# A change to a kernel

A Trainium2 kernel in Tile. Each change is traced through the code before it is run; then its result is given, and at the end why.

## The inputs

From the reference program:

~~~python
D_MODEL = 1024
BATCH = 1
SEQ = 1024
DEPTH = 1
HEAD_DIM = 64
HEADS_PER_GROUP = 8
DILATED_GROUPS = ((128, 1), (512, 4), (2048, 16))
N_ATTN_HEADS = HEADS_PER_GROUP * len(DILATED_GROUPS)
ATTN_QKV_WIDTH = N_ATTN_HEADS * HEAD_DIM
ATTN_OUT_WIDTH = HEADS_PER_GROUP * HEAD_DIM
N_FOURIER_GROUPS = 4
FOURIER_GROUP_DIM = 128
FOURIER_WIDTH = N_FOURIER_GROUPS * FOURIER_GROUP_DIM
D_FF = 4 * D_MODEL
NUM_BUCKETS = 32
REL_MAX_DISTANCE = 1024
Q_OFF = 0
K_OFF = Q_OFF + ATTN_QKV_WIDTH
V_OFF = K_OFF + ATTN_QKV_WIDTH
F_OFF = V_OFF + ATTN_QKV_WIDTH
GA_OFF = F_OFF + FOURIER_WIDTH
GF_OFF = GA_OFF + D_MODEL
IN_WIDTH = GF_OFF + D_MODEL
DEEPNORM_ALPHA = (2 * DEPTH) ** 0.25
DEEPNORM_BETA = (8 * DEPTH) ** -0.25
LN_EPS = 1e-5
NEG_INF = -1e30
kernel_name = "hybrid_fourier_dilated_attn_encoder"
_drawn_inputs = setup_inputs
def setup_inputs(seed: int = 0) -> dict:
    key = jax.random.key(seed)
    ks = jax.random.split(key, 16)
    f32 = jnp.float32
    nrm = lambda k, shape, scale: jax.random.normal(k, shape, f32) * scale
    return {
        "x": nrm(ks[0], (BATCH, SEQ, D_MODEL), 1.0),
        "rel_bias": nrm(ks[1], (NUM_BUCKETS, N_ATTN_HEADS), 0.1),
        "w_in": nrm(ks[2], (DEPTH, D_MODEL, IN_WIDTH), D_MODEL ** -0.5),
        "w_fourier_out": nrm(ks[3], (DEPTH, FOURIER_WIDTH, D_MODEL), DEEPNORM_BETA * FOURIER_WIDTH ** -0.5),
        "w_attn_out": nrm(ks[4], (DEPTH, ATTN_OUT_WIDTH, D_MODEL), DEEPNORM_BETA * ATTN_OUT_WIDTH ** -0.5),
        "w_out": nrm(ks[5], (DEPTH, D_MODEL, D_MODEL), DEEPNORM_BETA * D_MODEL ** -0.5),
        "ln1_g": 1.0 + nrm(ks[6], (DEPTH, D_MODEL), 0.02),
        "ln1_b": nrm(ks[7], (DEPTH, D_MODEL), 0.02),
        "w_up": nrm(ks[8], (DEPTH, D_MODEL, D_FF), D_MODEL ** -0.5),
        "b_up": nrm(ks[9], (DEPTH, D_FF), 0.02),
        "w_down": nrm(ks[10], (DEPTH, D_FF, D_MODEL), DEEPNORM_BETA * D_FF ** -0.5),
        "b_down": nrm(ks[11], (DEPTH, D_MODEL), 0.02),
        "ln2_g": 1.0 + nrm(ks[12], (DEPTH, D_MODEL), 0.02),
        "ln2_b": nrm(ks[13], (DEPTH, D_MODEL), 0.02),
    }
def setup_inputs(seed=0):
    import zlib
    import numpy as np
    out = dict(_drawn_inputs(seed))
    spreads = {}
    factors = {'rel_bias': 8.0,
     'w_attn_out': 3.436,
     'ln1_b': 2.766,
     'b_up': 4.658,
     'b_down': 3.946,
     'ln2_g': 2.889,
     'ln2_b': 2.747}
    for name, (base, spread) in spreads.items():
        noise = np.random.default_rng([zlib.crc32(name.encode()), seed]).standard_normal(out[name].shape)
        drawn = base * np.exp(spread * noise) if base else spread * noise
        out[name] = __import__('jax').numpy.asarray(drawn.astype(out[name].dtype))
    for name, factor in factors.items():
        out[name] = (out[name] * factor).astype(out[name].dtype)
    return out
~~~

## The kernel

This version passes the check below. Parts that the changes do not touch are left out, as marked.

~~~python
import math
from contextlib import ExitStack
import numpy as np
import concourse.bass as bass
import concourse.tile as tile
from concourse import mybir
from concourse.masks import make_identity
from concourse._compat import with_exitstack
F32 = mybir.dt.float32
F32R = mybir.dt.float32r
AF = mybir.ActivationFunctionType
ALU = mybir.AluOpType
D = 1024
NEG = -1e30
ALPHA = 2 ** 0.25
EPS = 1e-5
QK_SCALE = 0.125
NE = 1024
E_OFF = (0, 384, 768)
PB = {"mm": 3, "s": 2, "pt": 2, "o": 1}
BANKS = ("mm", "mm", "mm", "s", "s", "pt", "pt", "o")
@with_exitstack
def tile_hybrid_layer(ctx, tc, a, out):
    nc = tc.nc
    const = ctx.enter_context(tc.tile_pool(name="const", bufs=1))
    ring = ctx.enter_context(tc.tile_pool(name="ring", bufs=1))
    dram = ctx.enter_context(tc.tile_pool(name="dram", bufs=1, space=bass.MemoryType.DRAM))
    psum = ctx.enter_context(tc.tile_pool(name="psum", bufs=1, space=bass.MemoryType.PSUM))
    serial = [0]
    def nm(s):
        serial[0] += 1
        return f"{s}_{serial[0]}"
    def T(tag, bufs, cols):
        def make(shape, dt=F32, name=tag):
            assert math.prod(shape[1:]) <= cols, (tag, shape)
            return ring.tile(shape, dt, tag=tag, bufs=bufs, name=nm(name))
        return make
    U = T("U", 31, 1032)
    wr = T("wr", 3, 1028)
    wh = T("wh", 5, 1024)
    wl = T("wl", 5, 1024)
    half = T("S", 8, 512)
    tmp = T("PT", 6, 514)
    def ps(tag):
        return psum.tile([128, 512], F32, tag=tag, bufs=PB[tag], name=nm("p" + tag))
    def split(src, h, l):
        nc.scalar.copy(h, src)
        nc.vector.tensor_tensor(l, src, h.bitcast(F32), op=ALU.subtract)
    def weights(src, shape):
        r = wr(shape)
        nc.sync.dma_start(r, src)
        h, l = wh(shape, F32R), wl(shape, F32R)
        split(r, h, l)
        return h, l
    def mm3(o, lh, ll, rh, rl, first, last):
        nc.tensor.matmul(o, lh, rh, start=first, stop=False)
        nc.tensor.matmul(o, lh, rl, start=False, stop=False)
        nc.tensor.matmul(o, ll, rh, start=False, stop=last)
    zero = const.tile([128, 1], F32, name="zero")
    nc.vector.memset(zero, 0.0)
    eps = const.tile([128, 1], F32, name="eps")
    nc.vector.memset(eps, EPS)
    warm = const.tile([128, 1], F32, name="warm")
    nc.scalar.copy(warm, zero)
    ident = const.tile([128, 128], F32, name="ident")
    make_identity(nc, ident)
    xh, xl = [], []
    def v_cols(g, t):
        if g == 0:
            return slice(64 + 128 * t, 192 + 128 * t)
        if g == 1:
            r, b = divmod(t, 2)
            return slice(512 * b + r, 512 * b + r + 509, 4)
        return slice(t, t + 1017, 8)
    def v_lhs(g, t, k):
        if g == 0 and t == 7:
            return xeh[:, k, :], xel[:, k, :]
        c = v_cols(g, t)
        return xh[k][:, c], xl[k][:, c]
    def v_alloc():
        return [U([128, 2, 512], name="v") for _ in range(4)]
    V = {0: v_alloc()}
    xTk = a["xT"].rearrange("(k p) n -> p k n", p=128)
    accs = [ps(t) for t in BANKS]
    vw = {}
    for k in range(8):
        x = wr([128, 1024])
        xh.append(U([128, 1024], F32R, "xh"))
        xl.append(U([128, 1024], F32R, "xl"))
        if k == 0:
            w0 = tmp([128, 512]), tmp([128, 512])
            for c in range(2):
                s = slice(512 * c, 512 * c + 512)
                nc.sync.dma_start(x[:, s], a["xT"][0:128, s])
                nc.sync.dma_start(w0[c], a["wv"][0, 0, :, c])
                split(x[:, s], xh[0][:, s], xl[0][:, s])
                vw[c] = tmp([128, 512], F32R), tmp([128, 512], F32R)
                split(w0[c], *vw[c])
            xeh, xel = U([128, 8, 128], F32R, "xe"), U([128, 8, 128], F32R, "xe")
            xer = wr([128, 8, 128])
            nc.sync.dma_start(xer[:, :, 0:64], xTk[:, :, 960:1024])
            nc.sync.dma_start(xer[:, :, 64:128], xTk[:, :, 0:64])
            split(xer, xeh, xel)
        else:
            nc.sync.dma_start(x, a["xT"][128 * k:128 * k + 128])
            split(x, xh[k], xl[k])
            if k % 2 == 0:
                w = weights(a["wv"][0, k // 2], [128, 2, 512])
                for c in range(2):
                    vw[k + c] = w[0][:, c], w[1][:, c]
        for t in range(8):
            mm3(accs[t], *v_lhs(0, t, k), *vw[k], k == 0, k == 7)
    for t in range(8):
        (nc.vector.tensor_copy if t % 2 else nc.scalar.copy)(V[0][t // 2][:, t % 2], accs[t])
    def values(g):
        V[g] = v_alloc()
        w = [weights(a["wv"][g, u], [128, 2, 512]) for u in range(4)]
        for t in range(8):
            p = ps("mm")
            for k in range(8):
                mm3(p, *v_lhs(g, t, k), w[k // 2][0][:, k % 2], w[k // 2][1][:, k % 2], k == 0, k == 7)
            (nc.vector.tensor_copy if t % 2 else nc.scalar.copy)(V[g][t // 2][:, t % 2], p)
    bd = dram.tile([24, NE], F32, name="bd")
    chan = const.tile([128, 129], F32, name="chan")
    def bias_rows():
        nc.sync.dma_start(chan, a["chan"])
        rb = const.tile([33, 24], F32, name="rb")
        nc.vector.memset(rb[32:33], NEG)
        nc.sync.dma_start(rb[0:32], a["rel_bias"])
        e = wr([33, NE])
        nc.sync.dma_start(e, a["onehot"])
        rows = U([24, NE])
        for c in range(2):
            p = ps("pt")
            nc.tensor.matmul(p[0:24], rb, e[:, 512 * c:512 * c + 512], start=True, stop=True)
            nc.vector.tensor_copy(rows[:, 512 * c:512 * c + 512], p[0:24])
        nc.sync.dma_start(bd, rows)
    def bias_tile(g, hp):
        n = 128 if g == 2 else 256
        b = tmp([128, 2, 256], name="bias")
        for hh in range(2):
            off = bd.offset + (8 * g + 2 * hp + hh) * NE + E_OFF[g]
            nc.sync.dma_start(b[:, hh, :n], bass.AP(tensor=bd.tensor, offset=off, ap=[[1, 128], [1, n]]))
        return b
    od = dram.tile([3, 4, 128, 1024], F32, name="od")
    sd = dram.tile([3, 4, 4, 1024], F32, name="sd")
    def project(g, hp):
        qk = []
        for i in range(2):
            w = weights(a["wqk"][g, hp, i], [128, 8, 128])
            t = U([128, 1024], name="qk")
            for c in range(2):
                p = ps("mm")
                for k in range(8):
                    mm3(p, w[0][:, k], w[1][:, k], xh[k][:, 512 * c:512 * c + 512],
                        xl[k][:, 512 * c:512 * c + 512], k == 0, k == 7)
                if g == 0:
                    o, v = t[:, 512 * c:512 * c + 512], p
                elif g == 1:
                    o = t.rearrange("p (r j) -> p r j", r=4)[:, :, 128 * c:128 * c + 128]
                    v = p.rearrange("p (j r) -> p r j", r=4)
                else:
                    o = t.rearrange("p (a n) -> p a n", a=8)[:, :, 64 * c:64 * c + 64]
                    v = p.rearrange("p (n a) -> p a n", a=8)
                if i == 0:
                    nc.scalar.mul(o, v, QK_SCALE)
                else:
                    nc.scalar.copy(o, v)
# ... lines 169 to 183 left out
    def attention(g, hp, q, k, bias):
        st = const.tile([128, 2, 2, 8], F32, tag="st", bufs=2, name=nm("st"))
# ... lines 186 to 209 left out
        acc = {}
# ... lines 211 to 214 left out
                p = ps("pt")
# ... lines 216 to 269 left out
        p = ps("pt")
# ... lines 271 to 273 left out
        for kh in range(4):
# ... lines 275 to 282 left out
            else:
                nc.scalar.dma_start(dst.rearrange("(q a n) -> a q n", q=4, a=8),
                                    rows.rearrange("a (q n) -> a q n", q=4))
    def proj_half(w, c, tag="mm"):
        p = ps(tag)
        for k in range(8):
            mm3(p, w[0][:, k], w[1][:, k], xh[k][:, 512 * c:512 * c + 512], xl[k][:, 512 * c:512 * c + 512],
                k == 0, k == 7)
        return p
    def gates(name, d, make):
        w = weights(a[name][d], [128, 8, 128])
        g = []
        for c in range(2):
            p = proj_half(w, c)
            s = make([128, 512], name="gate")
            nc.scalar.activation(s, p, AF.Sigmoid)
            g.append(s)
        return g
    def fourier_weights(dh):
        wa, wb, we = (wr([128, 2, 512]) for _ in range(3))
# ... lines 303 to 306 left out
        nc.vector.tensor_tensor(we, wa, wb, op=ALU.add)
        nc.vector.tensor_tensor(wb, wa, wb, op=ALU.subtract)
        w4 = {}
        for key, src in (("e", we), ("o", wb)):
# ... lines 311 to 319 left out
    todo = [(g, hp) for g in range(3) for hp in range(4)]
    cur = project(0, 0)
    bias_rows()
    for i, (g, hp) in enumerate(todo):
        bias = bias_tile(g, hp)
# ... lines 325 to 332 left out
    ad = dram.tile([3, 8, 1024], F32, name="ad")
# ... lines 334 to 342 left out
        def token(t, g):
            return t.rearrange("p (r j) -> p j r", r=(1, 4, 8)[g])
        def group(t, g):
            return t.rearrange("p (j r) -> p j r", r=(1, 4, 8)[g])
# ... lines 347 to 392 left out
            p = ps(("pt", "s")[d % 2])
# ... lines 394 to 401 left out
    mid = ps("mm")
# ... lines 403 to 411 left out
    def table(name, i, n):
        r = wr([128, 2, n])
        nc.sync.dma_start(r, a[name][i])
        h, l = U([128, 2, n], F32R, name), U([128, 2, n], F32R, name)
        nc.scalar.copy(h, r)
        nc.gpsimd.tensor_tensor(l, r, h.bitcast(F32), op=ALU.subtract)
        tables[name].append((h, l))
    accs = [ps(t) for t in ("s", "s", "pt", "pt", "o", "mm", "mm", "mm")]
    for k in range(8):
# ... lines 421 to 431 left out
        for t in range(4):
            s = slice(128 * t, 128 * t + 128)
            mm3(accs[t][:, :260], eh[:, 0, s], el[:, 0, s], ch[:, :260], cl[:, :260], k == 0, k == 7)
        for t in range(4):
            s = slice(128 * t, 128 * t + 128)
            mm3(accs[4 + t][:, :256], eh[:, 1, s], el[:, 1, s], ch[:, 260:], cl[:, 260:], k == 0, k == 7)
        if k % 2:
            table(*(("cos", 0, 514), ("cos", 1, 514), ("sin", 0, 512), ("sin", 1, 512))[k // 2])
# ... lines 440 to 442 left out
    a4h = const.tile([128, 4, 4], F32R, name="a4h")
    a4l = const.tile([128, 4, 4], F32R, name="a4l")
    for t in range(4):
        split(accs[t][:, 4:260], abh[t // 2][:, t % 2, 0:256], abl[t // 2][:, t % 2, 0:256])
        split(accs[t][:, 0:4], a4h[:, t], a4l[:, t])
    for t in range(4):
        split(accs[4 + t][:, :256], abh[t // 2][:, t % 2, 256:512], abl[t // 2][:, t % 2, 256:512])
    CC = ((0, 258), (258, 514))
    pth, ptl = U([128, 2, 514], F32R, "pth"), U([128, 2, 514], F32R, "ptl")
    qth, qtl = U([128, 2, 512], F32R, "qth"), U([128, 2, 512], F32R, "qtl")
    p4 = tmp([128, 514], F32R, "p4")
    nc.vector.tensor_copy(p4, zero.to_broadcast([128, 514]))
    for m in range(3):
        M = 4 if m == 2 else 128
        for ci, (c0, c1) in enumerate(CC):
            p = ps(("mm", "s")[ci])[:M, :c1 - c0]
            for t in range(4):
                ms = slice(0, 4) if m == 2 else slice(4 + 128 * m, 132 + 128 * m)
                if m == 2:
                    lh, ll = a4h[:, t], a4l[:, t]
                else:
                    lh, ll = (v[t // 2][:, t % 2, 128 * m:128 * m + 128] for v in (abh, abl))
                mm3(p, lh, ll, cosh[t // 2][:, t % 2, c0:c1], cosl[t // 2][:, t % 2, c0:c1], t == 0, False)
            nc.tensor.matmul(p, mh5[:, ms], alt[:, c0:c1], start=False, stop=False)
            nc.tensor.matmul(p, ml5[:, ms], alt[:, c0:c1], start=False, stop=True)
            if m < 2:
                split(p, pth[:, m, c0:c1], ptl[:, m, c0:c1])
            else:
                nc.scalar.copy(p4[0:4, c0:c1], p)
                nc.scalar.copy(p4[64:68, c0:c1], p)
                nc.vector.tensor_tensor(p4[32:36, c0:c1], p, p4[0:4, c0:c1].bitcast(F32), op=ALU.subtract)
    for m in range(2):
        p = ps("pt")
        for t in range(4):
            lh, ll = (v[t // 2][:, t % 2, 256 + 128 * m:384 + 128 * m] for v in (abh, abl))
            mm3(p, lh, ll, sinh[t // 2][:, t % 2], sinl[t // 2][:, t % 2], t == 0, t == 3)
        split(p, qth[:, m], qtl[:, m])
    merged = []
    for d in range(8):
        if d == 1:
            group_weights()
        gate = gates("wgf", d, tmp) if d else gate_f0
        if d == 3:
            w4n = fourier_weights(1)
        if d % 4 == 0:
            w4, ws = w4n
        dc = slice(128 * (d % 4), 128 * (d % 4) + 128)
        yp = []
        for c0, c1 in CC:
            p = ps("s")[:, :c1 - c0]
            for m in range(2):
                mm3(p, w4["e"][0][:, m, dc], w4["e"][1][:, m, dc], pth[:, m, c0:c1], ptl[:, m, c0:c1], m == 0, False)
            nc.tensor.matmul(p, ws[0:68, dc], p4[0:68, c0:c1], start=False, stop=True)
            yp.append(p)
        p = ps("pt")
        for m in range(2):
            mm3(p, w4["o"][0][:, m, dc], w4["o"][1][:, m, dc], qth[:, m], qtl[:, m], m == 0, m == 1)
        yq = tmp([128, 512])
        nc.scalar.copy(yq, p)
        y = U([128, 1024], name="mg")
        nc.vector.tensor_tensor(y[:, 0:258], yp[0], yq[:, 0:258], op=ALU.subtract)
        nc.vector.tensor_tensor(y[:, 258:512], yp[1][:, 0:254], yq[:, 258:512], op=ALU.subtract)
        nc.vector.tensor_copy(y[:, 512:513], yp[1][:, 254:255])
        nc.vector.tensor_tensor(y[:, 1023:766:-1], yp[0][:, 1:258], yq[:, 1:258], op=ALU.add)
        nc.vector.tensor_tensor(y[:, 766:512:-1], yp[1][:, 0:254], yq[:, 258:512], op=ALU.add)
        for c in range(2):
            s = slice(512 * c, 512 * c + 512)
            nc.vector.tensor_tensor(y[:, s], y[:, s], gate[c], op=ALU.mult)
        merged.append(y)
        if d in (1, 3, 5):
            combine(d // 2)
    gate_a0 = gates("wga", 0, tmp)
    combine(3)
    def attn_out(d, gate):
        dc = slice(128 * (d % 2), 128 * (d % 2) + 128)
        for c in range(2):
            s = slice(512 * c, 512 * c + 512)
            p = ps("s")
            for hp in range(4):
                mm3(p, wo[0][:, hp, dc], wo[1][:, hp, dc], ath[hp][:, s], atl[hp, c], hp == 0, hp == 3)
            nc.vector.tensor_tensor(gate[c], gate[c], p, op=ALU.mult)
            nc.vector.tensor_tensor(merged[d][:, s], merged[d][:, s], gate[c], op=ALU.add)
    prev = None
    for d in range(8):
        g = gates("wga", d, tmp) if d else gate_a0
        if d:
            attn_out(d - 1, prev)
        if d % 2 == 0:
            wo = weights(a["wao"][d // 2], [128, 4, 256])
        prev = g
    attn_out(7, prev)
    mgh, mgl = {}, {}
    for c in range(2):
        for d in range(8):
            if d % 2 == 0:
                mgh[c, d // 2] = U([128, 2, 512], F32R, "mgh")
                mgl[c, d // 2] = U([128, 2, 512], F32R, "mgl")
            split(merged[d][:, 512 * c:512 * c + 512], mgh[c, d // 2][:, d % 2], mgl[c, d // 2][:, d % 2])
    def row(name):
        t = U([128, 1024], name=name)
        src = a[name]
        nc.sync.dma_start(t, bass.AP(tensor=src.tensor, offset=src.offset, ap=[[0, 128], [1, 1024]]))
        return t
    def norm_stats(z, halves=(0, 1), st=None):
        if st is None:
            st = const.tile([128, 2, 6], F32, tag="lnst", bufs=2, name=nm("lnst"))
        for i in halves:
            nc.vector.bn_stats(st[:, i], z[:, 512 * i:512 * i + 512])
        return st
    def norm_scale(st, also=None):
        q = const.tile([128, 6], F32, tag="lnq", bufs=2, name=nm("lnq"))
        nc.vector.bn_aggr(q[:, 0:2], st)
        v, r, t = q[:, 1:2], q[:, 2:3], q[:, 3:4]
        nc.scalar.activation(r, v, AF.Sqrt, bias=eps)
        nc.vector.tensor_scalar(q[:, 4:5], v, EPS, None, op0=ALU.add)
        v = q[:, 4:5]
        nc.vector.reciprocal(r, r)
        nc.vector.scalar_tensor_tensor(t, r, r, v, op0=ALU.mult, op1=ALU.mult)
        nc.vector.tensor_scalar(t, t, -0.5, 1.5, op0=ALU.mult, op1=ALU.add)
        nc.vector.tensor_tensor(r, r, t, op=ALU.mult)
        if also is None:
            return q[:, 0:1], r
        nc.vector.tensor_scalar(q[:, 5:6], r, also, None, op0=ALU.mult)
        return q[:, 0:1], r, q[:, 5:6]
    g1, b1, bdn = row("ln1_g"), row("ln1_b"), row("b_down")
    nc.vector.scalar_tensor_tensor(bdn, b1, ALPHA, bdn, op0=ALU.mult, op1=ALU.add)
    bup = const.tile([128, 32], F32, name="bup")
    nc.sync.dma_start(bup, a["b_up"])
    wup = {}
    acc = []
    h1h, h1l = {}, {}
    late = []
    def transposed(hf, t, h):
        tc_ = slice(128 * t, 128 * t + 128)
        for q in range(2):
            p = ps("s")
            for i in range(4):
                k = 4 * q + i
                nc.tensor.transpose(p[:, 128 * i:128 * i + 128], h[:, 128 * k:128 * k + 128], ident)
            for i in range(2):
                dp = 2 * q + i
                if t == 0:
                    h1h[hf, dp] = U([128, 2, 512], F32R, "h1h")
                    h1l[hf, dp] = U([128, 2, 512], F32R, "h1l")
                split(p[:, 256 * i:256 * i + 256].rearrange("p (d n) -> p d n", d=2),
                      h1h[hf, dp][:, :, tc_], h1l[hf, dp][:, :, tc_])
    for hf in range(2):
        zs = [U([128, 1024], name="z") for _ in range(4)]
        for c in range(2):
            s = slice(512 * c, 512 * c + 512)
            w = [weights(a["wout"][c, u], [128, 2, 512]) for u in range(4)]
            if hf and c:
                wup[0] = weights(a["wup"][0], [128, 8, 128])
            for t in range(4):
                p = ps("mm")
                tc_ = slice(128 * t, 128 * t + 128)
                xr = tmp([128, 512])
                nc.sync.dma_start(xr, a["xr"][512 * hf + 128 * t:512 * hf + 128 * t + 128, s])
                for k in range(8):
                    mm3(p, mgh[hf, k // 2][:, k % 2, tc_], mgl[hf, k // 2][:, k % 2, tc_],
                        w[k // 2][0][:, k % 2], w[k // 2][1][:, k % 2], k == 0, k == 7)
                if len(late) > 1 or late and c == 0:
                    transposed(*late.pop(0))
                nc.vector.scalar_tensor_tensor(zs[t][:, s], xr, ALPHA, p, op0=ALU.mult, op1=ALU.add)
                if hf and c and t == 3:
                    wup[1] = weights(a["wup"][1], [128, 8, 128])
                if c == 1:
                    h = U([128, 1024], name="h1")
                    mu, r, ra = norm_scale(norm_stats(zs[t]), ALPHA)
                    nc.vector.scalar_tensor_tensor(h, zs[t], mu, g1, op0=ALU.subtract, op1=ALU.mult)
                    ac = zs[t]
                    nc.scalar.mul(ac, h, ra)
                    if t < 3:
                        nc.scalar.mul(h, h, r)
                        nc.gpsimd.tensor_tensor(h, h, b1, op=ALU.add)
                    else:
                        nc.vector.scalar_tensor_tensor(h, h, r, b1, op0=ALU.mult, op1=ALU.add)
                    nc.gpsimd.tensor_tensor(ac, ac, bdn, op=ALU.add)
                    acc.append(ac)
                    late.append((hf, t, h))
    hid = {}
    def up(fs):
        w = {f: wup[f] if f in wup else weights(a["wup"][f], [128, 8, 128]) for f in fs}
        for f in fs:
            hid[f] = U([128, 1024], F32R, "hid"), []
        for c in range(2):
            while c and late:
                transposed(*late.pop(0))
            for f in fs:
                p = ps("mm")
                for k in range(8):
                    mm3(p, w[f][0][:, k], w[f][1][:, k], h1h[c, k // 2][:, k % 2], h1l[c, k // 2][:, k % 2],
                        k == 0, k == 7)
                r, q = tmp([128, 512]), tmp([128, 512])
                nc.scalar.activation(r, p, AF.Relu, bias=bup[:, f:f + 1])
                nc.vector.tensor_tensor(q, r, r, op=ALU.mult)
                l = half([128, 512], F32R, "hidl")
                split(q, hid[f][0][:, 512 * c:512 * c + 512], l)
                hid[f][1].append(l)
    def down(fs, after):
        w = [weights(a["wdn"][f], [128, 1024]) for f in fs]
        for t in range(8):
            for c in range(2):
                s = slice(512 * c, 512 * c + 512)
                p = ps(("s", "pt")[c])
                for i, f in enumerate(fs):
                    hh, ls = hid[f]
                    mm3(p, hh[:, 128 * t:128 * t + 128], ls[t // 4][:, 128 * (t % 4):128 * (t % 4) + 128],
                        w[i][0][:, s], w[i][1][:, s], i == 0, i == len(fs) - 1)
                nc.vector.tensor_tensor(acc[t][:, s], acc[t][:, s], p, op=ALU.add)
            after(t)
    groups = [range(f, f + 2) for f in range(0, 28, 2)] + [range(28, 32)]
    up(groups[0])
    for i, fs in enumerate(groups):
        if i + 1 < len(groups):
            for f in groups[i + 1][::2]:
                up((f, f + 1))
            down(fs, lambda t: None)
        else:
            g2, b2 = row("ln2_g"), row("ln2_b")
            def finish(t):
                z = acc[t]
                mu, r = norm_scale(norm_stats(z))
                for c in range(2):
                    s = slice(512 * c, 512 * c + 512)
                    nc.vector.scalar_tensor_tensor(z[:, s], z[:, s], mu, g2[:, s], op0=ALU.subtract, op1=ALU.mult)
                    if t < 7:
                        nc.scalar.mul(z[:, s], z[:, s], r)
                        nc.gpsimd.tensor_tensor(z[:, s], z[:, s], b2[:, s], op=ALU.add)
                    else:
                        nc.vector.scalar_tensor_tensor(z[:, s], z[:, s], r, b2[:, s], op0=ALU.mult, op1=ALU.add)
                    nc.sync.dma_start(out[128 * t:128 * t + 128, s], z[:, s])
            down(fs, finish)
def onehot():
    half_ = 16
    def bucket(rel):
        rel = np.asarray(rel)
        ret = np.where(rel > 0, half_, 0)
        n = np.abs(rel)
        f = np.maximum(n, 1).astype(np.float32)
        large = 8 + (np.log(f / 8) / math.log(1024 / 8) * (half_ - 8)).astype(np.int32)
        return (ret + np.where(n < 8, n, np.minimum(large, half_ - 1))).astype(np.int32)
    e = np.zeros((33, NE), np.float32)
    for g, dil in ((0, 1), (1, 4)):
        for i in range(384):
            dd = 191 - i
            e[bucket(dd * dil) if abs(dd) <= 64 else 32, E_OFF[g] + i] = 1
    for i in range(256):
        dd = 127 - i
        e[32 if dd % 2 else bucket(dd // 2 * 16), E_OFF[2] + i] = 1
    return e
def layouts(x, rel_bias, w_in, w_fourier_out, w_attn_out, w_out, ln1_g, ln1_b, w_up, b_up, w_down, b_down, ln2_g, ln2_b):
    c = lambda v: np.ascontiguousarray(v, dtype=np.float32)
    wi = np.asarray(w_in[0])
    a = {}
# ... lines 698 to 710 left out
    a["w64"] = c(w4[:, :, 64].transpose(2, 0, 1, 3).reshape(2, 4, 512))
    n = np.arange(512)[:, None]
    k = np.arange(514)[None, :]
    ang = 2 * np.pi * ((n * k) % 1024) / 1024
    cos = np.cos(ang) * (k < 513)
    a["cos"] = c(cos.reshape(2, 2, 128, 514).transpose(0, 2, 1, 3))
    a["sin"] = c(np.sin(ang[:, :512]).reshape(2, 2, 128, 512).transpose(0, 2, 1, 3))
    a["alt"] = c(np.where(k < 513, 1 - 2 * (k % 2), 0))
    ch = np.arange(128)[:, None]
    ac = 2 * np.pi * ((ch * np.arange(65)[None]) % 128) / 128
    a["chan"] = c(np.concatenate([np.cos(ac[:, 64:65]), np.cos(ac[:, :64]),
                                  np.sin(ac[:, :64])], 1) / math.sqrt(1024 * 128))
    a["wao"] = c(np.asarray(w_attn_out[0]).reshape(4, 128, 4, 256).transpose(2, 1, 0, 3))
    a["wout"] = c(np.asarray(w_out[0]).reshape(4, 2, 128, 2, 512).transpose(3, 0, 2, 1, 4))
    a["wup"] = c(np.asarray(w_up[0]).reshape(8, 128, 32, 128).transpose(2, 1, 0, 3))
    a["wdn"] = c(np.asarray(w_down[0]).reshape(32, 128, 1024))
    a["b_up"] = c(np.asarray(b_up[0]).reshape(32, 128).T)
    for name, v in (("ln1_g", ln1_g), ("ln1_b", ln1_b), ("b_down", b_down), ("ln2_g", ln2_g), ("ln2_b", ln2_b)):
        a[name] = c(v[0])
    return a
def kernel(**inputs):
    import concourse.bacc as _bacc
    import concourse.tile as _tile
    from concourse import mybir as _mybir
    from concourse.bass_utils import run_bass_kernel_spmd as _run
    nc = _bacc.Bacc("TRN2", target_bir_lowering=False, num_devices=1)
    arrays, aps = {}, {}
    for name, v in layouts(**inputs).items():
        arrays[f"in_{name}_dram"] = v
        aps[name] = nc.dram_tensor(f"in_{name}_dram", v.shape, _mybir.dt.from_np(v.dtype), kind="ExternalInput").ap()
    out = nc.dram_tensor("out_0_dram", (1024, 1024), F32, kind="ExternalOutput").ap()
    with _tile.TileContext(nc) as tc:
        tile_hybrid_layer(tc, aps, out)
    r = _run(nc, [arrays], core_ids=[0])
    return r.results[0]["out_0_dram"].reshape(1, 1024, 1024)
~~~

## The check

Each version is built for the chip and then run in the instruction-level simulator with its race detector on. The run must end, and the outputs must be finite and agree with the reference within bounds. A version can fail by a data race, a semaphore race, a deadlock, NaN or inf, wrong values, a read of memory that it has not written, or a refusal by the build. The simulator fills memory that was never written with NaN and refuses most reads of bytes that still belong to an earlier tile. Tile gives a tile its slot at its first write; tiles of one tag take their slots in the order in which the code first writes them, while other ready work may be reordered; a deadlock over slots is found when the kernel is built.

## Change 1, to the kernel above

~~~diff
--- before.py
+++ after.py
@@ -23,22 +23,22 @@
 def tile_hybrid_layer(ctx, tc, a, out):
     nc = tc.nc
     const = ctx.enter_context(tc.tile_pool(name="const", bufs=1))
-    ring = ctx.enter_context(tc.tile_pool(name="ring", bufs=1))
+    ring_scope = tc.tile_pool(name="ring", bufs=1)
+    pools = {"ring": ring_scope.__enter__()}
     dram = ctx.enter_context(tc.tile_pool(name="dram", bufs=1, space=bass.MemoryType.DRAM))
     psum = ctx.enter_context(tc.tile_pool(name="psum", bufs=1, space=bass.MemoryType.PSUM))
     serial = [0]
     def nm(s):
         serial[0] += 1
         return f"{s}_{serial[0]}"
-    def T(tag, bufs, cols):
+    def T(tag, bufs, cols, pool="ring"):
         def make(shape, dt=F32, name=tag):
             assert math.prod(shape[1:]) <= cols, (tag, shape)
-            return ring.tile(shape, dt, tag=tag, bufs=bufs, name=nm(name))
+            return pools[pool].tile(shape, dt, tag=tag, bufs=bufs, name=nm(name))
         return make
     U = T("U", 31, 1032)
     wr = T("wr", 3, 1028)
-    wh = T("wh", 5, 1024)
-    wl = T("wl", 5, 1024)
+    wh = wl = T("w", 10, 1024)
     half = T("S", 8, 512)
     tmp = T("PT", 6, 514)
     def ps(tag):
@@ -52,10 +52,10 @@
         h, l = wh(shape, F32R), wl(shape, F32R)
         split(r, h, l)
         return h, l
-    def mm3(o, lh, ll, rh, rl, first, last):
-        nc.tensor.matmul(o, lh, rh, start=first, stop=False)
-        nc.tensor.matmul(o, lh, rl, start=False, stop=False)
-        nc.tensor.matmul(o, ll, rh, start=False, stop=last)
+    def mm3(o, lh, ll, rh, rl, first, last, on=False):
+        nc.tensor.matmul(o, lh, rh, start=first, stop=False, skip_group_check=on)
+        nc.tensor.matmul(o, lh, rl, start=False, stop=False, skip_group_check=on)
+        nc.tensor.matmul(o, ll, rh, start=False, stop=last, skip_group_check=on)
     zero = const.tile([128, 1], F32, name="zero")
     nc.vector.memset(zero, 0.0)
     eps = const.tile([128, 1], F32, name="eps")
@@ -538,8 +538,8 @@
                 mgh[c, d // 2] = U([128, 2, 512], F32R, "mgh")
                 mgl[c, d // 2] = U([128, 2, 512], F32R, "mgl")
             split(merged[d][:, 512 * c:512 * c + 512], mgh[c, d // 2][:, d % 2], mgl[c, d // 2][:, d % 2])
-    def row(name):
-        t = U([128, 1024], name=name)
+    def row(name, make=U):
+        t = make([128, 1024], name=name)
         src = a[name]
         nc.sync.dma_start(t, bass.AP(tensor=src.tensor, offset=src.offset, ap=[[0, 128], [1, 1024]]))
         return t
@@ -568,10 +568,10 @@
     nc.vector.scalar_tensor_tensor(bdn, b1, ALPHA, bdn, op0=ALU.mult, op1=ALU.add)
     bup = const.tile([128, 32], F32, name="bup")
     nc.sync.dma_start(bup, a["b_up"])
-    wup = {}
-    acc = []
-    h1h, h1l = {}, {}
+    accd = dram.tile([8, 128, 1024], F32, name="accd")
     late = []
+    raw = {}
+    TB = {n: ([], []) for n in ("B11", "B21", "T2", "T3", "T4", "T1", "B22")}
     def transposed(hf, t, h):
         tc_ = slice(128 * t, 128 * t + 128)
         for q in range(2):
@@ -582,17 +582,75 @@
             for i in range(2):
                 dp = 2 * q + i
                 if t == 0:
-                    h1h[hf, dp] = U([128, 2, 512], F32R, "h1h")
-                    h1l[hf, dp] = U([128, 2, 512], F32R, "h1l")
-                split(p[:, 256 * i:256 * i + 256].rearrange("p (d n) -> p d n", d=2),
-                      h1h[hf, dp][:, :, tc_], h1l[hf, dp][:, :, tc_])
+                    raw[hf, dp] = U([128, 2, 512], name="h1t")
+                (nc.vector.tensor_copy if i else nc.scalar.copy)(
+                    raw[hf, dp][:, :, tc_], p[:, 256 * i:256 * i + 256].rearrange("p (d n) -> p d n", d=2))
+        if hf == 0 and t == 3:
+            plain_block("B11", 0)
+        if hf == 1 and t == 3:
+            for i in range(2):
+                token_blocks(i, 1)
+    def plain_block(name, d0):
+        for dp in range(d0, d0 + 2):
+            h_, l_ = U([128, 2, 512], F32R, "tb"), U([128, 2, 512], F32R, "tb")
+            split(raw[0, dp], h_, l_)
+            for v, x in zip(TB[name], (h_, l_)):
+                v.append(x)
+    def token_blocks(i, e):
+        cs = slice(256 * e, 256 * e + 256)
+        b11, b21, b12, b22 = (raw[f, d][:, :, cs] for f, d in ((0, i), (0, 2 + i), (1, i), (1, 2 + i)))
+        sub = nc.vector.tensor_tensor
+        def put(name, src, eng=nc.vector):
+            if e == 0:
+                for v in TB[name]:
+                    v.append(U([128, 2, 512], F32R, "tb"))
+            h_, l_ = (v[i][:, :, cs] for v in TB[name])
+            nc.scalar.copy(h_, src)
+            eng.tensor_tensor(l_, src, h_.bitcast(F32), op=ALU.subtract)
+        t3 = tmp([128, 2, 256], name="t3")
+        nc.gpsimd.tensor_tensor(t3, b22, b12, op=ALU.subtract)
+        sub(b12, b12, b11, op=ALU.subtract)
+        sub(b11, b22, b12, op=ALU.subtract)
+        put("T2", b11)
+        put("T3", t3, nc.gpsimd)
+        sub(b21, b21, b11, op=ALU.subtract)
+        put("T4", b21)
+        put("T1", b12)
+        put("B22", b22, nc.gpsimd)
+    def weight_blocks(pair, out, which):
+        wa = wr([128, 1024], name="wup")
+        nc.sync.dma_start(wa, a["wup"][2 * pair].rearrange("p k c -> p (k c)"))
+        if which:
+            wb = wr([128, 1024], name="wup")
+            nc.sync.dma_start(wb, a["wup"][2 * pair + 1].rearrange("p k c -> p (k c)"))
+        def put(name, src):
+            t = out[name] = wh([128, 2, 512], F32R, "wb")
+            split(src, t[:, 0], t[:, 1])
+        pool = nc.gpsimd.tensor_tensor
+        a11, a12 = wa[:, :512], wa[:, 512:]
+        if which != 1:
+            put("A11", a11)
+            put("A12", a12)
+        if which == 0:
+            return
+        a21, a22 = wb[:, :512], wb[:, 512:]
+        s3 = tmp([128, 512], name="s3")
+        pool(s3, a11, a21, op=ALU.subtract)
+        pool(a21, a21, a22, op=ALU.add)
+        pool(a11, a21, a11, op=ALU.subtract)
+        put("S2", a11)
+        put("S1", a21)
+        put("S3", s3)
+        pool(a12, a12, a11, op=ALU.subtract)
+        put("S4", a12)
+        put("A22", a22)
+    START = 4
+    WB = [{} for _ in range(16)]
     for hf in range(2):
         zs = [U([128, 1024], name="z") for _ in range(4)]
         for c in range(2):
             s = slice(512 * c, 512 * c + 512)
             w = [weights(a["wout"][c, u], [128, 2, 512]) for u in range(4)]
-            if hf and c:
-                wup[0] = weights(a["wup"][0], [128, 8, 128])
             for t in range(4):
                 p = ps("mm")
                 tc_ = slice(128 * t, 128 * t + 128)
@@ -604,8 +662,9 @@
                 if len(late) > 1 or late and c == 0:
                     transposed(*late.pop(0))
                 nc.vector.scalar_tensor_tensor(zs[t][:, s], xr, ALPHA, p, op0=ALU.mult, op1=ALU.add)
-                if hf and c and t == 3:
-                    wup[1] = weights(a["wup"][1], [128, 8, 128])
+                if hf and c and t == 2:
+                    for x in range(START):
+                        weight_blocks(x, WB[x], 0)
                 if c == 1:
                     h = U([128, 1024], name="h1")
                     mu, r, ra = norm_scale(norm_stats(zs[t]), ALPHA)
@@ -618,61 +677,215 @@
                     else:
                         nc.vector.scalar_tensor_tensor(h, h, r, b1, op0=ALU.mult, op1=ALU.add)
                     nc.gpsimd.tensor_tensor(ac, ac, bdn, op=ALU.add)
-                    acc.append(ac)
+                    nc.sync.dma_start(accd[4 * hf + t], ac)
                     late.append((hf, t, h))
-    hid = {}
-    def up(fs):
-        w = {f: wup[f] if f in wup else weights(a["wup"][f], [128, 8, 128]) for f in fs}
-        for f in fs:
-            hid[f] = U([128, 1024], F32R, "hid"), []
+    def block_steps(pair):
+        w = WB[pair]
+        ba, bb = bup[:, 2 * pair:2 * pair + 1], bup[:, 2 * pair + 1:2 * pair + 2]
+        bank, part = {}, {}
+        def product(x, y, b, tag=None):
+            first = tag is not None
+            if first:
+                bank[b] = ps(tag)
+            for k in range(4):
+                ks = slice(128 * k, 128 * k + 128)
+                h_, l_ = (v[k // 2][:, k % 2] for v in TB[y])
+                mm3(bank[b], w[x][:, 0, ks], w[x][:, 1, ks], h_, l_, first and k == 0, k == 3, True)
+        def keep(name):
+            part[name] = tmp([128, 512], name="part")
+            nc.scalar.copy(part[name], bank["x"])
+        def done(name, src, bias):
+            r, q = tmp([128, 512]), half([128, 512], name="q")
+            nc.scalar.activation(r, src, AF.Relu, bias=bias)
+            nc.vector.tensor_tensor(q, r, r, op=ALU.mult)
+            return q
+        def joined(name, b):
+            t = part[name]
+            nc.vector.tensor_tensor(t, t, bank[b], op=ALU.add)
+            return t
+        pool = nc.gpsimd.tensor_tensor
+        q = {}
+        strassen = pair < PAIRS
+        def save(name, t):
+            if strassen:
+                nc.sync.dma_start(qd[pair, NAMES.index(name)], t)
+        def plain(i, c, t):
+            if not strassen:
+                nc.sync.dma_start(qp[2 * (pair - PAIRS) + i, :, 512 * c:512 * c + 512], t)
+        def step0():
+            product("A11", "B11", "x", "o" if pair == 3 else "mm")
+            keep("r1")
+            product("A12", "B21", "y", "pt")
+            q[11] = done("A11", joined("r1", "y"), ba)
+            save("A11", q[11])
+            plain(0, 0, q[11])
+        def step1():
+            product("S2", "T2", "x")
+            keep("r2")
+            product("S1", "T1", "z", "s")
+            product("S3", "T3", "x")
+            keep("r3")
+            q[22] = done("A22", joined("r3", "z"), bb)
+            save("A22", q[22])
+            plain(1, 1, q[22])
+        def step2():
+            product("S4", "B22", "z")
+            q[21] = done("A21", joined("r2", "z"), ba)
+            plain(0, 1, q[21])
+            if strassen:
+                s3 = half([128, 512], name="q")
+                pool(s3, q[11], q[21], op=ALU.subtract)
+                save("S3", s3)
+                pool(q[21], q[21], q[22], op=ALU.add)
+                save("S1", q[21])
+                pool(q[11], q[21], q[11], op=ALU.subtract)
+                save("S2", q[11])
+            product("A22", "T4", "x")
+            q[12] = done("A12", bank["x"], bb)
+            save("A12", q[12])
+            plain(1, 0, q[12])
+            if strassen:
+                s4 = half([128, 512], name="q")
+                pool(s4, q[12], q[11], op=ALU.subtract)
+                save("S4", s4)
+        return [step0, step1, step2]
+    NAMES = ("A11", "A12", "S2", "S3", "A22", "S1", "S4")
+    PAIRS = 14
+    qd = dram.tile([PAIRS, 7, 128, 512], F32, name="qd")
+    qp = dram.tile([32 - 2 * PAIRS, 128, 1024], F32, name="qp")
+    plain_block("B21", 2)
+    for x in range(START):
+        weight_blocks(x, WB[x], 0)
+    steps = [block_steps(x) for x in range(16)]
+    for x in range(START):
+        steps[x][0]()
+        if x == 0:
+            while late:
+                if late[0][1] == 3:
+                    for i in range(2):
+                        token_blocks(i, 0)
+                transposed(*late.pop(0))
+    for x in range(16):
+        if x < START:
+            weight_blocks(x, WB[x], 1)
+        nxt = x + 1
+        if START <= nxt < 16:
+            weight_blocks(nxt, WB[nxt], 2)
+        steps[x][1]()
+        if START <= nxt < 16:
+            steps[nxt][0]()
+        steps[x][2]()
+        WB[x].clear()
+    ring_scope.__exit__(None, None, None)
+    pools["down"] = ctx.enter_context(tc.tile_pool(name="down", bufs=1, reuse_waits="tile"))
+    ac, ar, asp = (T(n, b, 1024, "down") for n, b in (("acc", 8), ("ar", 4), ("as", 10)))
+    br, bsp, bt, rows = (T(n, b, 1024, "down") for n, b in (("br", 12), ("bs", 10), ("bt", 2), ("row", 2)))
+    acc = []
+    for t in range(8):
+        acc.append(ac([128, 1024], name="acc"))
+        nc.sync.dma_start(acc[t], accd[t])
+    def a_block(name, pair):
+        r = ar([128, 2, 512])
+        nc.sync.dma_start(r, qd[pair:pair + 2, NAMES.index(name)].rearrange("b p n -> p b n"))
+        h_, l_ = asp([128, 2, 512], F32R), asp([128, 2, 512], F32R)
+        nc.scalar.copy(h_, r)
+        nc.gpsimd.tensor_tensor(l_, r, h_.bitcast(F32), op=ALU.subtract)
+        return h_, l_
+    def b_raw(pair):
+        r = {}
+        for i in range(2):
+            for c in range(2):
+                t = r[i, c] = br([128, 2, 512])
+                nc.sync.dma_start(t, a["wdn"][2 * pair + i:2 * pair + i + 3:2, :, 512 * c:512 * c + 512]
+                                  .rearrange("b p n -> p b n"))
+        return r
+    def b_split(src):
+        h_, l_ = bsp([128, 2, 512], F32R), bsp([128, 2, 512], F32R)
+        split(src, h_, l_)
+        return h_, l_
+    ORDER = (("A11", "B11"), ("A12", "B21"), ("S2", "T2"), ("S3", "T3"), ("A22", "T4"), ("S1", "T1"), ("S4", "B22"))
+    def b_block(name, r):
+        b11, b12, b21, b22 = r[0, 0], r[0, 1], r[1, 0], r[1, 1]
+        sub = nc.vector.tensor_tensor
+        if name == "B11":
+            return b_split(b11)
+        if name == "B21":
+            return b_split(b21)
+        if name == "T2":
+            t3 = r["t3"] = bt([128, 2, 512])
+            nc.gpsimd.tensor_tensor(t3, b22, b12, op=ALU.subtract)
+            sub(b11, t3, b11, op=ALU.add)
+            return b_split(b11)
+        if name == "T3":
+            return b_split(r["t3"])
+        if name == "T4":
+            sub(b21, b21, b11, op=ALU.subtract)
+            return b_split(b21)
+        if name == "T1":
+            sub(b12, b22, b11, op=ALU.subtract)
+            return b_split(b12)
+        return b_split(b22)
+    def add_up(p0, n):
+        r = [b_raw(p0 + d) for d in range(0, n, 2)]
+        def blocks(i):
+            x, y = ORDER[i]
+            return [a_block(x, p0 + d) for d in range(0, n, 2)], [b_block(y, v) for v in r]
+        bank = {}
+        chain, side = ("s", "s", "pt", "pt"), ("mm", "mm", "mm", "o")
+        def product(tags, new, lo, c, A, B):
+            for t in range(4):
+                if new:
+                    bank[tags, t] = ps(tags[t])
+                p = bank[tags, t]
+                ts = slice(128 * t, 128 * t + 128)
+                for d in range(n // 2):
+                    for e in range(2):
+                        mm3(p, A[d][0][:, e, ts], A[d][1][:, e, ts], B[d][0][:, e], B[d][1][:, e],
+                            new and d == e == 0, d == n // 2 - 1 and e == 1, True)
+                z = acc[t + lo][:, 512 * c:512 * c + 512]
+                nc.vector.tensor_tensor(z, z, p, op=ALU.add)
+        todo = ((chain, True, 0, 0), (side, True, 0, 0), (chain, False, 0, 1), (chain, False, 4, 1),
+                (chain, False, 4, 0), (side, True, 4, 1), (side, False, 0, 1))
+        nxt = blocks(0)
+        for i, how in enumerate(todo):
+            cur = nxt
+            if i < 6:
+                nxt = blocks(i + 1)
+            product(*how, *cur)
+    for p0, n in ((0, 4), (4, 4), (8, 4), (12, 2)):
+        add_up(p0, n)
+    g2, b2 = row("ln2_g", rows), row("ln2_b", rows)
+    def finish(t):
+        z = acc[t]
+        mu, r = norm_scale(norm_stats(z))
         for c in range(2):
-            while c and late:
-                transposed(*late.pop(0))
-            for f in fs:
-                p = ps("mm")
-                for k in range(8):
-                    mm3(p, w[f][0][:, k], w[f][1][:, k], h1h[c, k // 2][:, k % 2], h1l[c, k // 2][:, k % 2],
-                        k == 0, k == 7)
-                r, q = tmp([128, 512]), tmp([128, 512])
-                nc.scalar.activation(r, p, AF.Relu, bias=bup[:, f:f + 1])
-                nc.vector.tensor_tensor(q, r, r, op=ALU.mult)
-                l = half([128, 512], F32R, "hidl")
-                split(q, hid[f][0][:, 512 * c:512 * c + 512], l)
-                hid[f][1].append(l)
-    def down(fs, after):
-        w = [weights(a["wdn"][f], [128, 1024]) for f in fs]
-        for t in range(8):
-            for c in range(2):
-                s = slice(512 * c, 512 * c + 512)
-                p = ps(("s", "pt")[c])
-                for i, f in enumerate(fs):
-                    hh, ls = hid[f]
-                    mm3(p, hh[:, 128 * t:128 * t + 128], ls[t // 4][:, 128 * (t % 4):128 * (t % 4) + 128],
-                        w[i][0][:, s], w[i][1][:, s], i == 0, i == len(fs) - 1)
-                nc.vector.tensor_tensor(acc[t][:, s], acc[t][:, s], p, op=ALU.add)
-            after(t)
-    groups = [range(f, f + 2) for f in range(0, 28, 2)] + [range(28, 32)]
-    up(groups[0])
-    for i, fs in enumerate(groups):
-        if i + 1 < len(groups):
-            for f in groups[i + 1][::2]:
-                up((f, f + 1))
-            down(fs, lambda t: None)
-        else:
-            g2, b2 = row("ln2_g"), row("ln2_b")
-            def finish(t):
-                z = acc[t]
-                mu, r = norm_scale(norm_stats(z))
-                for c in range(2):
-                    s = slice(512 * c, 512 * c + 512)
-                    nc.vector.scalar_tensor_tensor(z[:, s], z[:, s], mu, g2[:, s], op0=ALU.subtract, op1=ALU.mult)
-                    if t < 7:
-                        nc.scalar.mul(z[:, s], z[:, s], r)
-                        nc.gpsimd.tensor_tensor(z[:, s], z[:, s], b2[:, s], op=ALU.add)
-                    else:
-                        nc.vector.scalar_tensor_tensor(z[:, s], z[:, s], r, b2[:, s], op0=ALU.mult, op1=ALU.add)
-                    nc.sync.dma_start(out[128 * t:128 * t + 128, s], z[:, s])
-            down(fs, finish)
+            s = slice(512 * c, 512 * c + 512)
+            nc.vector.scalar_tensor_tensor(z[:, s], z[:, s], mu, g2[:, s], op0=ALU.subtract, op1=ALU.mult)
+            if t < 7:
+                nc.scalar.mul(z[:, s], z[:, s], r)
+                nc.gpsimd.tensor_tensor(z[:, s], z[:, s], b2[:, s], op=ALU.add)
+            else:
+                nc.vector.scalar_tensor_tensor(z[:, s], z[:, s], r, b2[:, s], op0=ALU.mult, op1=ALU.add)
+            nc.sync.dma_start(out[128 * t:128 * t + 128, s], z[:, s])
+    rest = []
+    for f in range(2 * PAIRS, 32):
+        x, y = ar([128, 1024]), br([128, 1024])
+        nc.sync.dma_start(x, qp[f - 2 * PAIRS])
+        nc.sync.dma_start(y, a["wdn"][f])
+        v = [asp([128, 1024], F32R) for _ in range(2)] + [bsp([128, 1024], F32R) for _ in range(2)]
+        nc.scalar.copy(v[0], x)
+        nc.gpsimd.tensor_tensor(v[1], x, v[0].bitcast(F32), op=ALU.subtract)
+        split(y, v[2], v[3])
+        rest.append(v)
+    for t in range(8):
+        for c in range(2):
+            s = slice(512 * c, 512 * c + 512)
+            ts = slice(128 * t, 128 * t + 128)
+            p = ps(("s", "pt")[c])
+            for i, (xh_, xl_, yh_, yl_) in enumerate(rest):
+                mm3(p, xh_[:, ts], xl_[:, ts], yh_[:, s], yl_[:, s], i == 0, i == len(rest) - 1)
+            nc.vector.tensor_tensor(acc[t][:, s], acc[t][:, s], p, op=ALU.add)
+        finish(t)
 def onehot():
     half_ = 16
     def bucket(rel):
~~~

### Trace

1. Diff in order.
 - `ring` becomes a scope closed by hand, and `T` takes a pool name.
 - `wh` and `wl` merge into tag `w` (10 slots). `mm3` gains `skip_group_check`, and `row` gains a maker.
 - DRAM tiles `accd`, `qd` and `qp` are added, as are U tiles `raw` and `TB`.
 - `transposed` now stores F32 copies. `plain_block`, `token_blocks` and `weight_blocks` are added.
 - The wout loop calls `weight_blocks(x, WB[x], 0)` at t == 2 and stores `ac` to `accd`.
 - `block_steps` replaces `up`. Pool `down` with `a_block`, `b_block` and `add_up` replaces `down`. The last four f rows run as `rest`.

2. Space. The ring per partition, slots padded to 32 bytes, is 31·4128 + 3·4128 + 10·4096 + 8·2048 + 6·2080 = 210176 bytes, with the same tag totals as the passing version. `down` holds 8+4+10+12+10+2+2 = 48 tiles of 4096, or 196608 bytes. That is smaller, and it opens after the ring closes. `const` gains nothing. Space closes. Closing `ring` while `dram` and `psum` stay open leaves only `const` below it in SBUF. `reuse_waits="tile"` is a builder option whose meaning the printed lines do not give.

3. Merged tag `w`. `weights` writes h then l, so first writes alternate and the total of 10 is unchanged. Uses inside `fourier_weights` and similar are partly left out and are not judged.

4. Up algebra. Blocks are A = W rows f, B = h1ᵀ. From `wup[2*pair]`, `wa[:, :512]` is k 0..3, so a11; the rest is a12. `wb` gives a21 and a22. The in-place steps give S3 = a11−a21, S1 = a21+a22, S2 = S1−a11, S4 = a12−S2. `put("A11")` precedes the overwrite of a11.
 Token side: T1 = b12−b11, T2 = b22−T1, T3 = b22−b12, T4 = b21−T2, the negative of Winograd's.
 Bank x: P1 (r1), +S2T2 (r2), +S3T3 (r3), +A22T4, which is C21. Bank z: S1T1, then +S4B22. r1+y = C11, r3+z = C22, r2+z = C12. With f as rows, C12 is f0 with tokens 1, so the down operand "A21" with bias `ba` is right. C21 is f1 with tokens 0, "A12" with `bb`. All four match.

5. Does accumulation survive reads between products? Only the first product has start, and it covers [128,512], the whole bank. Later ones find every bit set and add. The Trainium skill's PSUM page says a partial sum may be read in the middle of a group if synchronised, and each bank is one Tile tile, so the matmuls and `keep` are ordered. `joined` has one PSUM input. Closes.

6. PSUM slots. At start, pairs 0, 1 and 2 hold the three "mm" banks and pair 3 holds "o" until each `step2`. y uses "pt" and frees at once. z and the transposes share two "s" banks. At x = 3, `steps[4][0]` takes "mm" after pairs 0 to 2 ended. At x = 14 two x banks are live. Closes.

7. `late`. hf 0 leaves (0,2) and (0,3), popped at hf 1, c 0. The second pop writes `B11` after all four t. hf 1 pops (1,0) at t2 and (1,1) at t3. In the start loop (1,2) goes first. Then `late[0][1] == 3` triggers `token_blocks(i, 0)`, whose columns 0:256 need t 0 and 1 only. (1,3) then triggers e = 1. `plain_block("B21", 2)` reads b21 before it is changed. Every column has been written before its read.

8. `weight_blocks(x, WB[x], 0)` appears twice: at t == 2 and after `plain_block("B21", 2)`. Do the duplicates block? At t == 2 wout holds 8 of 10 w slots. Pair 0 takes two and the rest wait for slots to free; t = 3's matmuls come later in code. Those need "mm", PT and U, not w or wr, and other ready work may be reordered, so they run and release. The first copies have only writers, so they free after being written. The second set replaces the dictionary entries. Wasteful, but not a fault of value.

9. w afterwards. x = 0: 5 new tiles after A11/A12 of pairs 0..3 are consumed by step0. x = 3: pair 3 holds 5, and pair 4 writes A11, A12, S2, S1, S3, making 10. S4 and A22 wait for `steps[3][1]`, which needs none of the waiting tiles. `wr` holds wa and wb, 2 of 3. Closes.

10. S and PT. Four q[11], then q22, q21, s3 and q12 make 8; s4 needs one of them to free, as s3 does after its DMA. In PT, s3, r2, r3 and the relu temporaries stay within six, and none waits for a later first write.

11. U, 31 slots, at the token blocks. raw 8, B11 4, B21 4, plus T2, T3, T4, T1 and B22 at 4 each (20), is 36. Deadlock? All twenty are first written at e = 0, while raw frees at e = 1.
 Before i = 1: 16 + h(1,3) + 10 = 27, so four more fit. `transposed(1, 3)` allocates no U, so it can run and free h. `token_blocks(0, 1)` writes only allocated tiles, then frees raw[0,0], raw[0,2], raw[1,0] and raw[1,2]. Now 4+4+4+10 = 22, leaving nine of the ten needed; the l tile of B22 is last. `token_blocks(1, 1)` does T2, T3, T4 and T1 without it, which frees raw[0,1], raw[0,3] and raw[1,1], and the last tile fits.
 The t3 tiles take PT in order and need no U. It therefore resolves, but only because ready work overtakes blocked work.

12. U before that: hf 1, c 1: mgh/mgl 8, z 4, raw 8, B11 4, rows 3, about three h: 30. hf 0: 16 + 4 + 3 + 3 + 4 = 30. Fits; ac of hf 0 frees after its store.

13. Down. T2 = t3+b11 = b22−b12+b11. b12 becomes b22−T2 = T1, and T4 = b21−T2. `todo`: P1 to C11, P2 to C11, U2 to C12 (lo 0, c 1), U3 to C22 (lo 4, c 1), the U3+A22T4 sum to C21 (lo 4, c 0), P5 to C22, P5+P3 to C12. Correct. Saved S1, S2, S3 and S4 match on the q side, and WAR against the DMA is tracked by Tile. `wdn` slices reach f = 27 at pair 12; `rest` takes 28..31.
 Slots: A and B splits need 4+4 of 10, br 8 of 12, bt 2. The chain uses s,s,pt,pt and the side mm×3,o, all eight banks, each drained before its tag returns.

14. Engines. Pool operations touch SBUF only, as the Trainium skill's PSUM page requires; PSUM reads are by ACT and DVE, one PSUM input each. New matmul operands are F32R.

15. Weighing. No wrong index, unwritten read or unordered pair was found. The riskiest access is the first write of the U tiles in step 11, closed by `if e == 0` placing all first writes early while e = 1 needs no new slots. Residual doubt is the scheduler at that tight point and the `reuse_waits` pool. The forecast is a pass.

Verdict before the run: it passes the check (chance of passing: 77 in 100).

### Result

The version passed the check.

## Why change 1 passed

A near version deadlocked:

~~~text
DeadlockException: Deadlock detected!
Tile tb_1210_7650 (needed by I-7652, InstTensorTensor from kernel.py::607) is waiting for a slot of tag 'U' of pool 'ring' (bufs=31); all of that tag's slots are held by b_down_1047_6791, h1t_1097_7087, h1t_1098_7089, h1t_1100_7096, h1t_1101_7098, h1t_1173_7514, h1t_1174_7516, h1t_1176_7523, h1t_1177_7525, ln1_b_1046_6789, ln1_g_1045_6787, tb_1136_7291, tb_1137_7292, tb_1138_7295, tb_1139_7296, tb_1140_7299, tb_1141_7300, tb_1142_7303, tb_1143_7304, tb_1198_7624, tb_1199_7625, tb_1200_7628, tb_1201_7629, tb_1202_7633, tb_1203_7634, tb_1204_7637, tb_1205_7638, tb_1206_7641, tb_1207_7642, tb_120 [cut]
[cut]
~~~

From that version to this one:

~~~diff
--- before.py
+++ after.py
@@ -587,12 +587,14 @@
                     raw[hf, dp][:, :, tc_], p[:, 256 * i:256 * i + 256].rearrange("p (d n) -> p d n", d=2))
         if hf == 0 and t == 3:
-            for dp in range(4):
-                h_, l_ = U([128, 2, 512], F32R, "tb"), U([128, 2, 512], F32R, "tb")
-                split(raw[0, dp], h_, l_)
-                for v, x in zip(TB["B21" if dp // 2 else "B11"], (h_, l_)):
-                    v.append(x)
-        if hf == 1 and t % 2:
+            plain_block("B11", 0)
+        if hf == 1 and t == 3:
             for i in range(2):
-                token_blocks(i, t // 2)
+                token_blocks(i, 1)
+    def plain_block(name, d0):
+        for dp in range(d0, d0 + 2):
+            h_, l_ = U([128, 2, 512], F32R, "tb"), U([128, 2, 512], F32R, "tb")
+            split(raw[0, dp], h_, l_)
+            for v, x in zip(TB[name], (h_, l_)):
+                v.append(x)
     def token_blocks(i, e):
         cs = slice(256 * e, 256 * e + 256)
@@ -752,11 +754,16 @@
     qd = dram.tile([PAIRS, 7, 128, 512], F32, name="qd")
     qp = dram.tile([32 - 2 * PAIRS, 128, 1024], F32, name="qp")
+    plain_block("B21", 2)
     for x in range(START):
         weight_blocks(x, WB[x], 0)
     steps = [block_steps(x) for x in range(16)]
     for x in range(START):
-        while x == 1 and late:
-            transposed(*late.pop(0))
         steps[x][0]()
+        if x == 0:
+            while late:
+                if late[0][1] == 3:
+                    for i in range(2):
+                        token_blocks(i, 0)
+                transposed(*late.pop(0))
     for x in range(16):
         if x < START:
~~~

The tightest place is tag `U` (31 slots) at the token blocks. With `e == 0`, `token_blocks` first-writes ten tiles per `i`, while the eight `raw` tiles are released only by the `e == 1` calls.

In the near version, `if hf == 1 and t % 2:` ran `e = 0` when (1,1) was popped at `t == 3`. That is before the code's `h = U([128, 1024], name="h1")` for that `t`. Its message lists three rows, eight `h1t` and eight `tb` from `B11` and `B21`. Counting serials adds ten `tb` for `i = 0` and likely `tb_1209`: 30. The 31st, past the cut, is likely the last `z`. `tb_1210` waits. Freeing `raw` needs `transposed(1, 3)`, which needs that `h`; the `h` stands behind `tb_1210` in the tag's write order, and the rows and `z` wait for it too.

The passing version calls `token_blocks(i, 0)` only at `late[0][1] == 3`, after every `h`, so rows and `z` can leave. Then 8 + 8 + 1 + 10 = 27 slots leave four, and `transposed(1, 3)` needs no new `U` slot. The rule, first writes of a tag in code order, is the check's own statement, which the message bears out.

On a chip. No chip run of this version is shown, and a pass in the simulator leaves that open.

The trace in hindsight. The forecast was right. Step 11 decided it: 36 tiles wanted, 27 held before `i = 1`, nine free after `e = 1` of `i = 0`; the recount agrees. Step 15 credits `if e == 0`, but that line is not in the diff from the near version, so it stood there too; the placement after the last `h`, traced in step 7, is what protects. Step 8 is false in "The first copies have only writers": `split` reads `t[:, 0]` in its subtraction; no matmul reads them, so they still free. The pass settles the scheduler doubt of steps 11 and 15 and the build's acceptance of `reuse_waits="tile"`. Step 3 set aside left-out uses of the merged tag.

To carry over. When a change first-writes many tiles of one tag that outlive the step, list what still holds that tag's slots at that point in code order, and, where the new tiles do not all fit, check that enough of those slots can be released by work that first-writes no tile of the same tag later.
